# A change to a kernel

A Trainium2 kernel in Tile. Each change is traced through the code before it is run; then its result is given, and at the end why.

## The inputs

From the reference program:

~~~python
D_MODEL = 2048
BATCH = 1
SEQ = 256
DEPTH = 2
GRID_W = 64
CTX_LEN = 256
D_MIX = D_MODEL
SGU_WIDTH = D_MIX // 2
SGU_GROUPS = 8
SGU_GROUP_DIM = SGU_WIDTH // SGU_GROUPS
CHUNK = 128
ATTN_WIDTH = D_MIX - SGU_WIDTH
HEAD_DIM = 128
N_Q_HEADS = ATTN_WIDTH // HEAD_DIM
N_KV_HEADS = 2
KV_WIDTH = N_KV_HEADS * HEAD_DIM
Q_BLOCK = 128
ROPE_THETA = 10000.0
EPS = 1e-6
SPLIT_POINTS = (
    SGU_WIDTH,
    2 * SGU_WIDTH,
    3 * SGU_WIDTH,
    3 * SGU_WIDTH + ATTN_WIDTH,
    3 * SGU_WIDTH + ATTN_WIDTH + KV_WIDTH,
    3 * SGU_WIDTH + ATTN_WIDTH + 2 * KV_WIDTH,
)
KV_START = SPLIT_POINTS[3]
KV_END = SPLIT_POINTS[5]
D_IN = SPLIT_POINTS[5] + ATTN_WIDTH
kernel_name = "hybrid_sgu_gqa_prefix_dit_block"
_drawn_inputs = setup_inputs
def setup_inputs(seed: int = 0) -> dict:
    key = jax.random.key(seed)
    ks = jax.random.split(key, 16)
    f32 = jnp.float32
    nrm = lambda k, shape: jax.random.normal(k, shape, f32)
    return {
        "x": nrm(ks[0], (BATCH, SEQ, D_MODEL)),
        "c": nrm(ks[1], (BATCH, D_MODEL)),
        "ctx": nrm(ks[2], (BATCH, CTX_LEN, D_MODEL)),
        "c_ctx": nrm(ks[3], (D_MODEL,)),
        "norm_w": 1.0 + 0.02 * nrm(ks[4], (DEPTH, D_MODEL)),
        "w_mod": 0.5 * D_MODEL ** -0.5 * nrm(ks[5], (DEPTH, D_MODEL, 3 * D_MODEL)),
        "b_mod": 0.01 * nrm(ks[6], (DEPTH, 3 * D_MODEL)),
        "w_in": D_MODEL ** -0.5 * nrm(ks[7], (DEPTH, D_MODEL, D_IN)),
        "w_sgu": CHUNK ** -0.5 * nrm(ks[8], (DEPTH, SGU_GROUPS, CHUNK, CHUNK)),
        "b_sgu": 1.0 + 0.02 * nrm(ks[9], (DEPTH, SGU_GROUPS, CHUNK)),
        "v_norm_w": 1.0 + 0.02 * nrm(ks[10], (DEPTH, SGU_GROUPS, SGU_GROUP_DIM)),
        "q_norm_w": 1.0 + 0.02 * nrm(ks[11], (DEPTH, HEAD_DIM)),
        "k_norm_w": 1.0 + 0.02 * nrm(ks[12], (DEPTH, HEAD_DIM)),
        "w_out": D_MIX ** -0.5 * nrm(ks[13], (DEPTH, D_MIX, D_MODEL)),
    }
def setup_inputs(seed=0):
    import zlib
    import numpy as np
    out = dict(_drawn_inputs(seed))
    spreads = {}
    factors = {'ctx': 5.516,
     'norm_w': 8.0,
     'b_mod': 6.729,
     'b_sgu': 8.0,
     'v_norm_w': 8.0,
     'q_norm_w': 8.0,
     'k_norm_w': 8.0}
    for name, (base, spread) in spreads.items():
        noise = np.random.default_rng([zlib.crc32(name.encode()), seed]).standard_normal(out[name].shape)
        drawn = base * np.exp(spread * noise) if base else spread * noise
        out[name] = __import__('jax').numpy.asarray(drawn.astype(out[name].dtype))
    for name, factor in factors.items():
        out[name] = (out[name] * factor).astype(out[name].dtype)
    return out
~~~

## The kernel

This version passes the check below.

~~~python
from contextlib import ExitStack
import concourse.bass as bass
import concourse.tile as tile
from concourse import mybir
from concourse._compat import with_exitstack
F32 = mybir.dt.float32
F32R = mybir.dt.float32r
AF = mybir.ActivationFunctionType
ALU = mybir.AluOpType
AX = mybir.AxisListType
PSUM = bass.MemoryType.PSUM
P = 128
D = 2048
KT = D // P
SEQ = 256
CTX = 256
NTOK = SEQ + CTX
D_IN = 5632
EPS = 1e-6
HD = 128
NLAT = SEQ // P
NT = NTOK // P
PE_MODS = 9
NHELD = 3
WAVE = [{2: (0,), 5: (1,), 8: (2,), 11: (3,), 12: (4,)}, {0: (0,), 3: (1,), 5: (2,), 7: (3,), 9: (4,)},
        {0: (0,), 2: (1,), 4: (2,), 6: (3,), 7: (4,)}]
LAT = (0, 1)
CTXT = (2, 3)
@with_exitstack
def mixer_kernel(ctx: ExitStack, tc: tile.TileContext, a, out):
    nc = tc.nc
    V, S, G, T = nc.vector, nc.scalar, nc.gpsimd, nc.tensor
    cp = ctx.enter_context(tc.tile_pool(name="const", bufs=1))
    u8 = ctx.enter_context(tc.tile_pool(name="u8", bufs=13))
    rawp = ctx.enter_context(tc.tile_pool(name="rawp", bufs=3))
    hlp = ctx.enter_context(tc.tile_pool(name="hlp", bufs=3))
    sp = ctx.enter_context(tc.tile_pool(name="small", bufs=2))
    accp = ctx.enter_context(tc.tile_pool(name="accp", bufs=4, space=PSUM))
    modp = ctx.enter_context(tc.tile_pool(name="modp", bufs=1, space=PSUM))
    msp = ctx.enter_context(tc.tile_pool(name="msp", bufs=3, space=PSUM))
    ctx.enter_context(tc.manual_schedule(engines={mybir.EngineType.PE}))
    cnt = [0]
    def nm(s):
        cnt[0] += 1
        return f"{s}_{cnt[0]}"
    def big(shape, dt=F32, s="big"):
        return u8.tile(shape, dt, tag="u8", name=nm(s))
    def ptile(shape, dt, s="pt"):
        return u8.tile(shape, dt, tag="pt", name=nm(s), bufs=2)
    def misc(s="ms"):
        return msp.tile([P, 512], F32, tag="ms", name=nm(s))
    def const(shape, s, dt=F32):
        return cp.tile(shape, dt, tag=s, name=nm(s))
    def small(shape, tag, dt=F32, bufs=None):
        kw = {} if bufs is None else {"bufs": bufs}
        return sp.tile(shape, dt, tag=tag, name=nm(tag), **kw)
    def t2(shape, s, dt=F32):
        return sp.tile(shape, dt, tag="t2", name=nm(s), bufs=8)
    def view(ap, pat, **kw):
        return ap.rearrange(pat, **kw)
    cc = const([P, KT, 2], "cc")
    nc.sync.dma_start(out=cc, in_=a["cc"])
    xT = []
    for g in range(4):
        t_ = big([P, 4, NTOK], s="xT")
        nc.sync.dma_start(out=t_, in_=view(a["xT"][4 * g * P:(4 * g + 4) * P], "(k p) t -> p k t", p=P))
        xT.append(t_)
    ident = const([P, P], "ident")
    G.dma_start(out=ident, in_=a["ident"])
    sel = const([P, 2], "sel")
    G.dma_start(out=sel, in_=a["sel"])
    ones = const([P, P], "ones")
    V.memset(ones, 1.0)
    nhalf = const([P, 16], "nhalf")
    V.memset(nhalf, -0.5)
    sc = const([P, KT, 32], "sc")
    V.memset(sc, 0.0)
    S.activation(sc[:, :, 0:2], cc, AF.Silu)
    def load_bc(dst, row):
        nc.sync.dma_start(out=dst, in_=row.partition_broadcast(P))
    def layer_consts(l):
        L = {"l": l}
        bm = const([P, 3 * KT], f"bm{l}")
        nc.sync.dma_start(out=bm, in_=a["bmt"][l])
        nw = const([P, KT], f"nw{l}")
        nc.sync.dma_start(out=nw, in_=a["nwt"][l])
        b1 = const([P, KT], f"b1{l}")
        V.tensor_scalar(out=b1, in0=bm[:, KT:2 * KT], scalar1=1.0, scalar2=None, op0=ALU.add)
        L["bm"], L["nw"], L["b1"] = bm, nw, b1
        for key in "ABG":
            L[key] = const([P, KT, 2], f"mod{key}{l}")
        return L
    def layer_consts2(l, L):
        vn = const([P, 8], "vn")
        nc.sync.dma_start(out=vn, in_=a["vnt"][l])
        L["vn"] = vn
        cs = t2([P, 2, 2, HD], "cs")
        nc.sync.dma_start(out=cs, in_=a["cossin"])
        for key, wname, scl in (("k", "k_norm_w", None), ("q", "q_norm_w", HD ** -0.5)):
            w = const([P, HD], "w" + key)
            load_bc(w, a[wname][l])
            if scl is not None:
                V.tensor_scalar(out=w, in0=w, scalar1=scl, scalar2=None, op0=ALU.mult)
            C = const([P, NLAT, HD], "C" + key)
            Sn = const([P, NLAT, HD], "S" + key)
            wb = view(w, "p (o d) -> p o d", o=1).broadcast_to([P, NLAT, HD])
            V.tensor_tensor(out=C, in0=cs[:, 0], in1=wb, op=ALU.mult)
            ws4 = view(w, "p (x h d) -> p x h d", x=2, h=2)
            for h in range(2):
                for n in range(NLAT):
                    V.tensor_tensor(
                        out=view(Sn[:, n], "p (x h d) -> p x h d", x=2, h=2)[:, :, h],
                        in0=view(cs[:, 1, n], "p (x h d) -> p x h d", x=2, h=2)[:, :, h],
                        in1=ws4[:, :, 1 - h], op=ALU.mult)
            L["w" + key], L["C" + key], L["S" + key] = w, C, Sn
    def raw_piece(W, col0, g):
        r = rawp.tile([P, 4, 512], F32, tag="raw", name=nm("raw"))
        nc.sync.dma_start(
            out=r, in_=view(W[4 * g * P:(4 * g + 4) * P, col0:col0 + 512], "(k p) n -> p k n", p=P))
        return r
    def split_piece(rs):
        n = rs.shape[1]
        hi = hlp.tile([P, 2, 512], F32R, tag="hi", name=nm("hi"))[:, :n]
        lo = hlp.tile([P, 2, 512], F32R, tag="lo", name=nm("lo"))[:, :n]
        S.copy(hi, rs)
        V.tensor_tensor(out=lo, in0=rs, in1=hi.bitcast(F32), op=ALU.subtract)
        return hi, lo
    def split_pieces(r):
        return [split_piece(r[:, 2 * s:2 * s + 2, :]) for s in range(2)]
    OFF = {"shift": 0, "scale": D, "gate": 2 * D}
    def mod_items(L, parts, on_pe, streams=(0, 1)):
        st = {}
        nb = sum(n for _, _, n in parts)
        wd = nb * P
        def load(g):
            def f():
                r = rawp.tile([P, 4, 512], F32, tag="raw", name=nm("raw"))
                o = 0
                for kind, kt, n in parts:
                    c0 = OFF[kind] + kt * P
                    nc.sync.dma_start(
                        out=r[:, :, o:o + n * P],
                        in_=view(a["w_mod"][L["l"], 4 * g * P:(4 * g + 4) * P, c0:c0 + n * P],
                                 "(k p) n -> p k n", p=P))
                    o += n * P
                st[g] = r
            return f
        def compute(g):
            def f():
                r = st[g]
                if g == 0:
                    if on_pe:
                        st["ps"] = modp.tile([P, 512], F32, tag="mod", name=nm("mod"))
                    else:
                        st["acc"] = {s: t2([P, 512], "macc") for s in streams}
                for j in range(4):
                    kt = 4 * g + j
                    if on_pe:
                        T.matmul(st["ps"][32 * j:32 * j + 32, :wd], sc[:, kt, :], r[:, j, :wd],
                                 start=(g == 0), stop=(g == 3))
                        continue
                    for s in streams:
                        acc = st["acc"][s]
                        if kt == 0:
                            V.tensor_scalar(out=acc, in0=r[:, j, :], scalar1=sc[:, kt, s:s + 1], scalar2=None,
                                            op0=ALU.mult)
                        else:
                            V.scalar_tensor_tensor(out=acc, in0=r[:, j, :], scalar=sc[:, kt, s:s + 1], in1=acc,
                                                   op0=ALU.mult, op1=ALU.add)
                if g == 3 and on_pe:
                    st["part"] = t2([P, 512], "part")[:, :wd]
                    V.tensor_copy(st["part"], st["ps"][:, :wd])
            return f
        def finish():
            p2 = view(misc("ab")[:, 0:8], "p (j c) -> p j c", c=2)
            for j in range(nb):
                js = slice(j * P, (j + 1) * P)
                if on_pe:
                    T.matmul(p2[:, j, :], st["part"][:, js], sel, start=True, stop=True)
                else:
                    for s in streams:
                        T.matmul(p2[:, j, s:s + 1], st["acc"][s][:, js], ones[:, 0:1], start=True, stop=True)
            s0, s1 = streams[0], streams[-1] + 1
            o = 0
            for kind, kt, n in parts:
                src = p2[:, o:o + n, s0:s1]
                o += n
                ks = slice(kt, kt + n)
                def bc(t_, off=0):
                    return view(t_[:, off + kt:off + kt + n], "p (j o) -> p j o", o=1).broadcast_to([P, n, s1 - s0])
                if kind == "shift":
                    V.tensor_tensor(out=L["B"][:, ks, s0:s1], in0=src, in1=bc(L["bm"]), op=ALU.add)
                elif kind == "scale":
                    A_ = L["A"][:, ks, s0:s1]
                    V.tensor_tensor(out=A_, in0=src, in1=bc(L["b1"]), op=ALU.add)
                    V.tensor_tensor(out=A_, in0=A_, in1=bc(L["nw"]), op=ALU.mult)
                else:
                    V.tensor_tensor(out=L["G"][:, ks, s0:s1], in0=src, in1=bc(L["bm"], 2 * KT), op=ALU.add)
        return [load(g) for g in range(4)], [compute(g) for g in range(4)], finish
    def ab_items(L, kt, n, on_pe):
        return mod_items(L, [("shift", kt, n), ("scale", kt, n)], on_pe)
    def gate_items(L, kt, on_pe, streams=(0, 1)):
        return mod_items(L, [("gate", kt, 4)], on_pe, streams)
    tasks = []
    def spawn(gen, wait=0):
        tasks.append([gen, wait])
    def tick():
        for t in list(tasks):
            if t[1] > 0:
                t[1] -= 1
                continue
            try:
                t[1] = (next(t[0]) or 1) - 1
            except StopIteration:
                tasks.remove(t)
    def drain_task(gen):
        for _ in gen:
            pass
    def mod_task(items, k):
        prev = None
        for ld, cmp_, fin in items:
            for g in range(4):
                ld[g]()
                yield k - 2
                if prev:
                    prev[0]()
                    yield 2
                    if prev[1]:
                        prev[1]()
                else:
                    yield 2
                prev = (cmp_[g], fin if g == 3 else None)
        prev[0]()
        yield 2
        prev[1]()
    def three(ps, lh, rh, first, last):
        (lhi, llo), (rhi, rlo) = lh, rh
        T.matmul(ps, lhi, rhi, start=first, stop=False)
        T.matmul(ps, lhi, rlo, start=False, stop=False)
        T.matmul(ps, llo, rhi, start=False, stop=last)
    class Job:
        def __init__(self, W, col0, kind, n, operand, evac, order=(0, 1, 2, 3), pre=None, post=None):
            self.W, self.col0, self.kind, self.n = W, col0, kind, n
            self.operand, self.evac, self.order = operand, evac, order
            self.pre, self.post = pre, post
            self.ps = {}
        def units(self, i, pc):
            kt0 = 4 * self.order[i // 2] + 2 * (i % 2)
            first, last = i == 0, i == 7
            if self.kind == "tok":
                for tt in self.n:
                    if first:
                        self.ps[tt] = accp.tile([P, 512], F32, tag="acc", name=nm("acc"))
                    for k in range(2):
                        three(self.ps[tt], self.operand(kt0 + k, tt), (pc[0][:, k, :], pc[1][:, k, :]),
                              first and k == 0, last and k == 1)
                    if last:
                        self.evac(tt, self.ps[tt])
                    yield
                return
            for fb in range(4):
                if first:
                    self.ps[fb] = accp.tile([P, 512], F32, tag="acc", name=nm("acc"))
                ps = self.ps[fb][:, :self.n]
                fs = slice(fb * P, (fb + 1) * P)
                for k in range(2):
                    three(ps, (pc[0][:, k, fs], pc[1][:, k, fs]), self.operand(kt0 + k),
                          first and k == 0, last and k == 1)
                if last:
                    self.evac(fb, ps)
                if self.n == NTOK or fb % 2:
                    yield
    LOOK = 2
    class Stream:
        def __init__(self, jobs):
            self.jobs = jobs
            self.seq = [(j, i) for j in jobs for i in range(8)]
            self.raw, self.pcs, self.nr, self.ns = {}, {}, 0, 0
        def ahead(self, n):
            while self.ns < min(n + LOOK + 1, len(self.seq)):
                while self.nr < min(self.ns + 4, len(self.seq)):
                    j, i = self.seq[self.nr]
                    if i % 2 == 0:
                        self.raw[self.nr // 2] = raw_piece(j.W, j.col0, j.order[i // 2])
                    self.nr += 1
                r = self.raw[self.ns // 2]
                h = self.ns % 2
                self.pcs[self.ns] = split_piece(r[:, 2 * h:2 * h + 2, :])
                self.ns += 1
        def run(self, first, last):
            for n in range(first, last):
                self.ahead(n)
                j, i = self.seq[n]
                if i == 0 and j.pre:
                    j.pre()
                for _ in j.units(i, self.pcs[n]):
                    tick()
                if i == 7 and j.post:
                    j.post()
    def rstd_of(ss, n, mean_n):
        r = small([P, 16], "rs", bufs=12)[:, :n]
        V.tensor_scalar(out=r, in0=ss, scalar1=1.0 / mean_n, scalar2=EPS, op0=ALU.mult, op1=ALU.add)
        G.tensor_tensor(out=r, in0=r, in1=nhalf[:, :n], op=ALU.pow)
        return r
    def bc_last(ap, n, w):
        return view(ap, "p (h o) -> p h o", o=1).broadcast_to([P, n, w])
    def head_norm(q, n):
        sq = t2([P, 512], "sq")[:, :n * HD]
        S.activation(view(sq, "p (h d) -> p h d", h=n), q, AF.Square)
        ss = small([P, 16], "ss", bufs=12)[:, :n]
        V.tensor_reduce(out=ss, in_=view(sq, "p (h d) -> p h d", h=n), axis=AX.X, op=ALU.add)
        r = rstd_of(ss, n, HD)
        V.tensor_tensor(out=q, in0=q, in1=bc_last(r, n, HD), op=ALU.mult)
    def norm_rope(L, key, q, n, tt):
        head_norm(q, n)
        if tt >= NLAT:
            wb = view(L["w" + key], "p (o d) -> p o d", o=1).broadcast_to([P, n, HD])
            V.tensor_tensor(out=q, in0=q, in1=wb, op=ALU.mult)
            return
        C = view(L["C" + key][:, tt], "p (o d) -> p o d", o=1).broadcast_to([P, n, HD])
        tm = t2([P, 512], "sq")[:, :n * HD]
        t2v = view(tm, "p (h x e d) -> p h x e d", h=n, x=2, e=2)
        qv = view(q, "p h (x e d) -> p h x e d", x=2, e=2)
        Sv = view(L["S" + key][:, tt], "p (o x e d) -> p o x e d", o=1, x=2, e=2)
        for e in range(2):
            V.tensor_tensor(out=t2v[:, :, :, e], in0=qv[:, :, :, 1 - e],
                            in1=Sv[:, :, :, e].broadcast_to([P, n, 2, 32]), op=ALU.mult)
        V.tensor_tensor(out=q, in0=q, in1=C, op=ALU.mult)
        V.tensor_tensor(out=q, in0=q, in1=view(tm, "p (h d) -> p h d", h=n), op=ALU.add)
    def evac_split(hi, lo, ps):
        S.copy(hi, ps)
        V.tensor_tensor(out=lo, in0=ps, in1=hi.bitcast(F32), op=ALU.subtract)
    def attention_task(L, kv, qa, units, done, pace):
        kT = big([P, 2, 2, NTOK], F32R, s="kT")
        kh = [view(kv[:, tt, 0:256], "p (h d) -> p h d", h=2) for tt in range(NT)]
        for tt in range(NT):
            norm_rope(L, "k", kh[tt], 2, tt)
            yield 2
        vs = big([P, 2, NT, 256], F32R, s="vs")
        for tt in range(NT):
            ps = misc("kt")
            for h in range(2):
                T.transpose(out=ps[:, h * P:(h + 1) * P], in_=kh[tt][:, h, :], identity=ident)
            ts = slice(tt * P, (tt + 1) * P)
            evac_split(kT[:, 0, :, ts], kT[:, 1, :, ts], view(ps[:, :256], "p (h d) -> p h d", h=2))
            evac_split(vs[:, 0, tt], vs[:, 1, tt], kv[:, tt, 256:])
            if tt == 0:
                norm_rope(L, "q", qa[units[0][0]][:, units[0][1]], 4, units[0][1])
            yield 1
        pairs = [(hf, tt, pr) for hf, tt in units for pr in range(2)]
        def queries(hf, tt, pr):
            ps = misc("qt")
            for i in range(2):
                T.transpose(out=ps[:, i * P:(i + 1) * P], in_=qa[hf][:, tt, 2 * pr + i, :], identity=ident)
            qT = [small([P, 2, P], f"qT{i}", F32R) for i in range(2)]
            evac_split(qT[0], qT[1], view(ps[:, :256], "p (h d) -> p h d", h=2))
            return qT
        def keys(tt):
            k0 = 0 if tt < NLAT else SEQ
            return k0, NTOK - k0, (NTOK - k0) // P
        def scores(hf, tt, qT, i):
            k0, nk, _ = keys(tt)
            s_ = misc("s")[:, :nk]
            three(s_, (qT[0][:, i], qT[1][:, i]), (kT[:, 0, hf, k0:], kT[:, 1, hf, k0:]), True, True)
            nmx = small([P, 1], "nmx", bufs=4)
            V.tensor_reduce(out=nmx, in_=s_, axis=AX.X, op=ALU.max, negate=True)
            p_ = small([P, 512], "p")[:, :nk]
            sm = small([P, 1], "sm", bufs=4)
            S.activation(p_, s_, AF.Exp, bias=nmx, accum_out=sm)
            V.reciprocal(sm, sm)
            V.tensor_scalar(out=p_, in0=p_, scalar1=sm, scalar2=None, op0=ALU.mult)
            return p_
        def turn(tt, p_, pt, i):
            _, nk, nkt = keys(tt)
            tp = misc("tp")
            for c in range(nkt):
                T.transpose(out=tp[:, c * P:(c + 1) * P], in_=p_[:, c * P:(c + 1) * P], identity=ident)
            evac_split(pt[:, 0, :nkt, i, :], pt[:, 1, :nkt, i, :], view(tp[:, :nk], "p (c q) -> p c q", c=nkt))
        def values(hf, tt, pr, pt):
            k0, _, nkt = keys(tt)
            o = misc("o")
            vc = slice(hf * HD, (hf + 1) * HD)
            for c in range(nkt):
                kt_ = k0 // P + c
                three(o[:, :256], (vs[:, 0, kt_, vc], vs[:, 1, kt_, vc]),
                      (view(pt[:, 0, c], "p h q -> p (h q)"), view(pt[:, 1, c], "p h q -> p (h q)")),
                      c == 0, c == nkt - 1)
            S.copy(qa[hf][:, tt, 2 * pr:2 * pr + 2, :], view(o[:, :256], "p (h q) -> p h q", h=2))
        yield 1
        qT = queries(*pairs[0])
        yield 2
        prev = None
        for n, (hf, tt, pr) in enumerate(pairs):
            pt = ptile([P, 2, 4, 2, P], F32R)
            p0 = scores(hf, tt, qT, 0)
            if pr == 0 and n + 2 < len(pairs):
                nh, nt_, _ = pairs[n + 2]
                norm_rope(L, "q", qa[nh][:, nt_], 4, nt_)
            yield pace[0]
            if prev:
                turn(*prev[1])
            yield pace[1]
            p1 = scores(hf, tt, qT, 1)
            if n + 1 < len(pairs):
                qT = queries(*pairs[n + 1])
            yield pace[2]
            turn(tt, p0, pt, 0)
            if prev:
                values(*prev[0])
            yield pace[3]
            prev = ((hf, tt, pr, pt), (tt, p1, pt, 1))
        yield 1
        turn(*prev[1])
        yield 2
        values(*prev[0])
        done.append(True)
    def gate_evac(func, buf, ntok):
        def f(fb, ps):
            t_ = t2([P, 512], "act")[:, :ntok]
            S.activation(t_, ps, func)
            b = buf[:, :, fb, :]
            V.tensor_tensor(out=b, in0=b, in1=view(t_, "p (n q) -> p n q", q=P), op=ALU.mult)
        return f
    def to_mix(buf, ntok, mk=big):
        hi = mk([P, 4, ntok], F32R, s="mh")
        lo = mk([P, 4, ntok], F32R, s="ml")
        for fb in range(4):
            b = buf[:, :, fb, :]
            h_ = view(hi[:, fb], "p (n q) -> p n q", q=P)
            S.copy(h_, b)
            V.tensor_tensor(out=view(lo[:, fb], "p (n q) -> p n q", q=P), in0=b, in1=h_.bitcast(F32),
                            op=ALU.subtract)
        return hi, lo
    def sgu_v(L, buf, hf, nt):
        def f(tt, ps):
            b = buf[:, tt]
            S.activation(b, view(ps, "p (g d) -> p g d", g=4), AF.Gelu_apprx_tanh)
            head_norm(b, 4)
        return f
    def sgu_consts(l, hf):
        ws = const([P, 4, P], "ws")
        G.dma_start(out=ws, in_=a["wst"][l][:, 4 * hf:4 * hf + 4, :])
        bs = const([P, 4, P], "bs")
        load_bc(view(bs, "p g t -> p (g t)"), view(a["b_sgu"][l, 4 * hf:4 * hf + 4], "g t -> (g t)"))
        return ws, bs
    def sgu_task(L, buf, hf, nt):
        ws, bs = sgu_consts(L["l"], hf)
        yield 5
        for g in range(4):
            gg = 4 * hf + g
            ps = misc("sg")[:, :nt * P]
            for tt in range(nt):
                T.matmul(ps[:, tt * P:(tt + 1) * P], buf[:, tt, g, :], ws[:, g, :], start=True, stop=True)
            V.scalar_tensor_tensor(
                out=buf[:, :, g, :], in0=view(ps, "p (n q) -> p n q", q=P), scalar=L["vn"][:, gg:gg + 1],
                in1=view(bs[:, g, :], "p (o q) -> p o q", o=1).broadcast_to([P, nt, P]),
                op0=ALU.mult, op1=ALU.add)
            yield 1
    def rows_diag(p1, nt):
        r = rstd_of(p1[:, :nt], nt, D)
        dg = t2([P, 512], "dg")
        for t in range(nt):
            V.tensor_scalar(out=dg[:, t * P:(t + 1) * P], in0=ident, scalar1=r[:, t:t + 1], scalar2=None,
                            op0=ALU.mult)
        return dg
    def rows_bc(dg, nt):
        pb = misc("rsb")
        for t in range(nt):
            ts = slice(t * P, (t + 1) * P)
            T.matmul(pb[:, ts], ones, dg[:, ts], start=True, stop=True)
        return pb[:, :nt * P]
    def rstd_rows(sums, n):
        nt = n // P
        p1 = misc("rs1")
        for t in range(nt):
            T.matmul(p1[:, t:t + 1], sums[:, t * P:(t + 1) * P], ones[:, 0:1], start=True, stop=True)
        return rows_bc(rows_diag(p1, nt), nt)
    def add_square(acc, xs, first):
        if first:
            S.activation(acc, xs, AF.Square)
            return
        q_ = t2([P, 512], "q2")[:, :xs.shape[-1]]
        S.activation(q_, xs, AF.Square)
        V.tensor_tensor(out=acc, in0=acc, in1=q_, op=ALU.add)
    def modulate(L, kt, stream, xs, rb, hi, lo):
        sl = slice(stream, stream + 1)
        t_ = t2([P, 512], "hm")[:, :xs.shape[-1]]
        V.scalar_tensor_tensor(out=t_, in0=xs, scalar=L["A"][:, kt, sl], in1=rb, op0=ALU.mult, op1=ALU.mult)
        S.activation(hi, t_, AF.Identity, bias=L["B"][:, kt, sl])
        V.scalar_tensor_tensor(out=lo, in0=t_, scalar=L["B"][:, kt, sl], in1=hi.bitcast(F32),
                               op0=ALU.add, op1=ALU.subtract)
    U0, VS0, ZA0, Q0, KV0, ZB0 = 0, 1024, 2048, 3072, 4096, 4608
    LATS, CTXS = slice(0, SEQ), slice(SEQ, NTOK)
    L0 = layer_consts(0)
    GROUPS = [(0,), (1,)] + [(k, k + 1) for k in range(2, KT, 2)]
    mods = [ab_items(L0, g[0], len(g), True) for g in GROUPS]
    for g in range(3):
        mods[0][0][g]()
    sums0 = t2([P, 512], "sums")
    for kt in range(KT):
        add_square(sums0, xT[kt // 4][:, kt % 4, :], kt == 0)
    rb0 = t2([P, 512], "rb")
    S.copy(rb0, rstd_rows(sums0, NTOK))
    for g in range(4):
        if g == 3:
            mods[0][0][g]()
        mods[0][1][g]()
    mods[0][2]()
    H = [None] * KT
    kv0 = big([P, NT, 512], s="kv")
    qa0 = [big([P, NT, 4, P], s="qa") for _ in range(2)]
    dst0 = [(KV0, kv0)] + [(Q0 + 512 * i, view(qa0[i], "p n h d -> p n (h d)")) for i in range(2)]
    hg = None
    for gi, grp in enumerate(GROUPS):
        n = len(grp)
        for kt in grp:
            if kt % 4 == 0:
                hg = (big([P, 4, NTOK], F32R, s="hh"), big([P, 4, NTOK], F32R, s="hl"))
            H[kt] = (hg[0][:, kt % 4, :], hg[1][:, kt % 4, :])
            for s, ts in ((0, LATS), (1, CTXS)):
                modulate(L0, kt, s, xT[kt // 4][:, kt % 4, ts], rb0[:, ts], H[kt][0][:, ts], H[kt][1][:, ts])
        pcs = []
        r = big([P, 4, 512], s="raw")
        for ci, (c0, _) in enumerate(dst0):
            if ci == 2:
                r = rawp.tile([P, 4, 512], F32, tag="raw", name=nm("raw"))
            rs = r[:, 2 * (ci % 2):2 * (ci % 2) + n, :]
            nc.sync.dma_start(
                out=rs, in_=view(a["w_in"][0, grp[0] * P:(grp[0] + n) * P, c0:c0 + 512], "(k p) n -> p k n", p=P))
            pcs.append(split_piece(rs))
        nxt = mods[gi + 1] if gi + 1 < len(GROUPS) else None
        if nxt:
            for f in nxt[0]:
                f()
        sched = WAVE[min(gi, len(WAVE) - 1)]
        for u in range(3 * NT + 1):
            if nxt:
                for f in sched.get(u, ()):
                    (nxt[2] if f == 4 else nxt[1][f])()
            if u == 3 * NT:
                break
            ci, tt = divmod(u, NT)
            dst = dst0[ci][1]
            ps = accp.tile([P, 512], F32, tag="acc", name=nm("acc"))
            ts = slice(tt * P, (tt + 1) * P)
            for kk, kt in enumerate(grp):
                three(ps, (H[kt][0][:, ts], H[kt][1][:, ts]), (pcs[ci][0][:, kk, :], pcs[ci][1][:, kk, :]),
                      kk == 0, kk == n - 1)
            if gi == 0:
                S.copy(dst[:, tt], ps)
            else:
                V.tensor_tensor(out=dst[:, tt], in0=ps, in1=dst[:, tt], op=ALU.add)
        if gi == 2:
            layer_consts2(0, L0)
            L1 = layer_consts(1)
    def rhs0(kt):
        return H[kt]
    def lhs0(kt, tt):
        ts = slice(tt * P, (tt + 1) * P)
        return H[kt][0][:, ts], H[kt][1][:, ts]
    w0 = a["w_in"][0]
    S2, MIX, done0 = [None, None], {}, []
    spawn(attention_task(L0, kv0, qa0, [(hf, tt) for hf in range(2) for tt in range(NT)], done0, (1, 1, 1, 2)))
    spawn(mod_task([ab_items(L1, 2 * c, 2, c < PE_MODS) for c in range(8)]
                   + [gate_items(L0, 4 * c, PE_MODS > 8) for c in range(4)], 7))
    def sgu_job0(hf):
        def pre():
            S2[hf] = big([P, NT, 4, P], s="s2")
        def post():
            spawn(sgu_task(L0, S2[hf], hf, NT))
        return Job(w0, VS0 + 512 * hf, "tok", range(NT), lhs0,
                   lambda tt, ps: sgu_v(L0, S2[hf], hf, NT)(tt, ps), pre=pre, post=post)
    def gate_job0(col0, func, buf, post=None):
        return Job(w0, col0, "feat", NTOK, rhs0, lambda fb, ps: gate_evac(func, buf(), NTOK)(fb, ps), post=post)
    def mix_post(g, buf, mk=big):
        def f():
            assert done0
            MIX[g] = to_mix(buf(), NTOK, mk)
        return f
    def mix0(kt):
        return MIX[kt // 4][0][:, kt % 4, :], MIX[kt // 4][1][:, kt % 4, :]
    x1 = [[None, None], [None, None]]
    sums1 = []
    def load_x1():
        MIX[1] = to_mix(S2[1], NTOK)
        sums1.append(view(t2([P, 512], "sums1"), "p (s t) -> p s t", s=2))
        for s, ts in ((0, LATS), (1, CTXS)):
            for i in range(2):
                x1[s][i] = big([P, 8, SEQ], s="x1")
                G.dma_start(out=x1[s][i], in_=view(a["xT"][8 * i * P:(8 * i + 8) * P, ts], "(k p) t -> p k t", p=P))
    def resid(L, kt, s, ps):
        xs = x1[s][kt // 8][:, kt % 8, :]
        V.scalar_tensor_tensor(out=xs, in0=ps, scalar=L["G"][:, kt, s:s + 1], in1=xs, op0=ALU.mult, op1=ALU.add)
        return xs
    def resid_sq(kt, s, ps):
        add_square(sums1[0][:, s], resid(L0, kt, s, ps), kt == 0)
    def out_job0(cn):
        def ev(fb, ps):
            for s, ts in ((0, LATS), (1, CTXS)):
                resid_sq(4 * cn + fb, s, ps[:, ts])
        return Job(a["w_out"][0], 512 * cn, "feat", NTOK, mix0, ev, order=(2, 3, 0, 1),
                   post=(lambda: layer_consts2(1, L1)) if cn == 0 else None)
    GELU, SILU = AF.Gelu_apprx_tanh, AF.Silu
    jobs = [
        sgu_job0(0),
        gate_job0(U0, GELU, lambda: S2[0]),
        gate_job0(ZA0, SILU, lambda: S2[0]),
        gate_job0(ZB0, SILU, lambda: qa0[0], mix_post(2, lambda: qa0[0], ptile)),
        gate_job0(ZB0 + 512, SILU, lambda: qa0[1], mix_post(3, lambda: qa0[1])),
        sgu_job0(1),
        gate_job0(U0 + 512, GELU, lambda: S2[1], mix_post(0, lambda: S2[0])),
        gate_job0(ZA0 + 512, SILU, lambda: S2[1], load_x1),
        out_job0(0), out_job0(1), out_job0(2), out_job0(3),
    ]
    w1 = a["w_in"][1]
    h1 = [None, None]
    qkv1 = {}
    def rhs1(kt):
        return h1[0][kt // 8][:, kt % 8, :], h1[0][2 + kt // 8][:, kt % 8, :]
    def lhs1(kt, tt):
        hh = h1[tt // NLAT]
        ts = slice((tt % NLAT) * P, (tt % NLAT + 1) * P)
        return hh[kt // 8][:, kt % 8, ts], hh[2 + kt // 8][:, kt % 8, ts]
    def q_job1(hf):
        def pre():
            if hf == 0:
                qkv1["q"] = big([P, 2, NLAT, 4, P], s="qa")
        def ev(tt, ps):
            S.copy(view(qkv1["q"][:, hf, tt], "p h d -> p (h d)"), ps)
        return Job(w1, Q0 + 512 * hf, "tok", LAT, lhs1, ev, pre=pre)
    done1, S3, MX = [], [], {}
    def kv_pre1():
        qkv1["kv"] = big([P, NT, 512], s="kv")
    def kv_post1():
        q = qkv1["q"]
        spawn(attention_task(L1, qkv1["kv"], [q[:, 0], q[:, 1]], [(hf, tt) for hf in range(2) for tt in LAT], done1, (2, 1, 2, 3)))
    def sgu_job1(hf):
        def pre():
            if hf == 0:
                S3.append(big([P, 2, NLAT, 4, P], s="s2"))
            else:
                spawn(mod_task([gate_items(L1, 4 * c, False, (0,)) for c in range(4)], 7))
        def post():
            spawn(sgu_task(L1, S3[0][:, hf], hf, NLAT))
        return Job(w1, VS0 + 512 * hf, "tok", LAT, lhs1,
                   lambda tt, ps: sgu_v(L1, S3[0][:, hf], hf, NLAT)(tt, ps), pre=pre, post=post)
    def gate_job1(col0, func, buf, g=None):
        def post():
            if g is None:
                return
            assert g < 2 or done1
            MX[g] = to_mix(buf(), SEQ)
        return Job(w1, col0, "feat", SEQ, rhs1, lambda fb, ps: gate_evac(func, buf(), SEQ)(fb, ps), post=post)
    def mix1(kt):
        return MX[kt // 4][0][:, kt % 4, :], MX[kt // 4][1][:, kt % 4, :]
    def out_job1(cn):
        def ev(fb, ps):
            kt = 4 * cn + fb
            nc.sync.dma_start(out=out[kt * P:(kt + 1) * P, :], in_=resid(L1, kt, 0, ps))
        return Job(a["w_out"][1], 512 * cn, "feat", SEQ, mix1, ev)
    jobs += [q_job1(0), q_job1(1), Job(w1, KV0, "tok", range(NT), lhs1,
                                      lambda tt, ps: S.copy(qkv1["kv"][:, tt], ps), pre=kv_pre1, post=kv_post1)]
    for hf in range(2):
        jobs += [sgu_job1(hf), gate_job1(U0 + 512 * hf, GELU, lambda hf=hf: S3[0][:, hf]),
                 gate_job1(ZA0 + 512 * hf, SILU, lambda hf=hf: S3[0][:, hf], hf)]
    jobs += [gate_job1(ZB0 + 512 * hf, SILU, lambda hf=hf: qkv1["q"][:, hf], 2 + hf) for hf in range(2)]
    jobs += [out_job1(cn) for cn in range(4)]
    st = Stream(jobs)
    n3 = 8 * 11
    st.run(0, n3)
    pl = [[accp.tile([P, 512], F32, tag="acc", name=nm("acc")) for _ in range(2)] for _ in range(2)]
    def last_unit(n, s, ts):
        _, i = st.seq[n]
        kt0 = 4 * (2, 3, 0, 1)[i // 2] + 2 * (i % 2)
        pc = st.pcs[n]
        for fb in range(4):
            o_ = pl[s][fb // 2][:, (fb % 2) * SEQ:(fb % 2 + 1) * SEQ]
            fs = slice(fb * P, (fb + 1) * P)
            for k in range(2):
                m = mix0(kt0 + k)
                three(o_, (pc[0][:, k, fs], pc[1][:, k, fs]), (m[0][:, ts], m[1][:, ts]),
                      i == 0 and k == 0 and fb % 2 == 0, i == 7 and k == 1 and fb % 2 == 1)
            if fb % 2:
                tick()
    def next_task(s):
        if s:
            yield 8
        for fb in range(4):
            resid_sq(12 + fb, s, pl[s][fb // 2][:, (fb % 2) * SEQ:(fb % 2 + 1) * SEQ])
        yield 6 if s else 2
        p1 = misc("rs1")
        for t in range(NLAT):
            T.matmul(p1[:, t:t + 1], sums1[0][:, s, t * P:(t + 1) * P], ones[:, 0:1], start=True, stop=True)
        dg = rows_diag(p1, NLAT)
        yield 2
        rb = t2([P, 512], "rb1")[:, :SEQ]
        S.copy(rb, rows_bc(dg, NLAT))
        hs = [None] * 4
        h1[s] = hs
        for kt in range(KT):
            if kt % 8 == 0:
                hs[kt // 8] = big([P, 8, SEQ], F32R, s="h1")
                hs[2 + kt // 8] = big([P, 8, SEQ], F32R, s="h1")
            modulate(L1, kt, s, x1[s][kt // 8][:, kt % 8, :], rb, hs[kt // 8][:, kt % 8, :],
                     hs[2 + kt // 8][:, kt % 8, :])
            if kt > 1:
                yield 1
    both = ((0, LATS), (1, CTXS))
    for n in range(n3, n3 + 8 - NHELD):
        st.ahead(n)
        for s, ts in both:
            last_unit(n, s, ts)
    for s, ts in both:
        for n in range(n3 + 8 - NHELD, n3 + 8):
            st.ahead(n)
            last_unit(n, s, ts)
        spawn(next_task(s))
    while h1[0] is None:
        tick()
    st.run(n3 + 8, len(st.seq))
    assert not tasks
def _layout(inputs):
    import numpy as np
    f = lambda k: np.ascontiguousarray(inputs[k])
    x, c, ctx, c_ctx = f("x"), f("c"), f("ctx"), f("c_ctx")
    per_part = lambda v, n: np.ascontiguousarray(v.reshape(v.shape[0], n, P).transpose(0, 2, 1))
    ar = {}
    ar["xT"] = np.ascontiguousarray(np.concatenate([x.reshape(SEQ, D), ctx.reshape(CTX, D)], axis=0).T)
    ar["cc"] = np.ascontiguousarray(np.stack([c.reshape(KT, P).T, c_ctx.reshape(KT, P).T], axis=-1))
    ar["w_mod"], ar["w_in"], ar["w_out"] = f("w_mod"), f("w_in"), f("w_out")
    b_mod = f("b_mod")
    ar["bmt"] = per_part(b_mod, 3 * KT)
    ar["nwt"] = per_part(f("norm_w"), KT)
    ar["wst"] = np.ascontiguousarray(f("w_sgu").transpose(0, 3, 1, 2))
    ar["b_sgu"] = f("b_sgu")
    ar["vnt"] = np.ascontiguousarray(f("v_norm_w").transpose(0, 2, 1))
    ar["q_norm_w"], ar["k_norm_w"] = f("q_norm_w"), f("k_norm_w")
    ar["ident"] = np.eye(P, dtype=np.float32)
    sel = np.zeros((P, 2), np.float32)
    for j in range(4):
        for s in range(2):
            sel[32 * j + s, s] = 1.0
    ar["sel"] = sel
    half = HD // 4
    inv = np.float32(10000.0) ** (-np.arange(0, HD // 2, 2, dtype=np.float32) / np.float32(HD // 2))
    t = np.arange(SEQ)
    ang_r = (t // 64).astype(np.float32)[:, None] * inv[None, :]
    ang_c = (t % 64).astype(np.float32)[:, None] * inv[None, :]
    ang = np.concatenate([ang_r, ang_r, ang_c, ang_c], axis=-1)
    sign = np.concatenate([-np.ones(half), np.ones(half), -np.ones(half), np.ones(half)]).astype(np.float32)
    cs = np.stack([np.cos(ang), np.sin(ang) * sign]).astype(np.float32)
    ar["cossin"] = np.ascontiguousarray(cs.reshape(2, NLAT, P, HD).transpose(2, 0, 1, 3))
    return ar
def kernel(**inputs):
    import numpy as np
    import concourse.bacc as bacc
    from concourse.bass_utils import run_bass_kernel_spmd
    nc = bacc.Bacc("TRN2", target_bir_lowering=False, num_devices=1)
    arrays, a = {}, {}
    for k, v in _layout(inputs).items():
        arrays["in_" + k] = v
        a[k] = nc.dram_tensor("in_" + k, v.shape, mybir.dt.from_np(v.dtype), kind="ExternalInput").ap()
    out = nc.dram_tensor("out", (D, SEQ), F32, kind="ExternalOutput").ap()
    with tile.TileContext(nc) as tc:
        mixer_kernel(tc, a, out)
    r = run_bass_kernel_spmd(nc, [arrays], core_ids=[0])
    return np.ascontiguousarray(r.results[0]["out"].T).reshape(1, SEQ, D)
~~~

## The check

Each version is built for the chip and then run in the instruction-level simulator with its race detector on. The run must end, and the outputs must be finite and agree with the reference within bounds. A version can fail by a data race, a semaphore race, a deadlock, NaN or inf, wrong values, a read of memory that it has not written, or a refusal by the build. The simulator fills memory that was never written with NaN and refuses most reads of bytes that still belong to an earlier tile. Tile gives a tile its slot at its first write; tiles of one tag take their slots in the order in which the code first writes them, while other ready work may be reordered; a deadlock over slots is found when the kernel is built.

## Change 1, to the kernel above

~~~diff
--- before.py
+++ after.py
@@ -20,7 +20,6 @@
 HD = 128
 NLAT = SEQ // P
 NT = NTOK // P
-PE_MODS = 9
 NHELD = 3
 WAVE = [{2: (0,), 5: (1,), 8: (2,), 11: (3,), 12: (4,)}, {0: (0,), 3: (1,), 5: (2,), 7: (3,), 9: (4,)},
         {0: (0,), 2: (1,), 4: (2,), 6: (3,), 7: (4,)}]
@@ -55,7 +54,7 @@
         kw = {} if bufs is None else {"bufs": bufs}
         return sp.tile(shape, dt, tag=tag, name=nm(tag), **kw)
     def t2(shape, s, dt=F32):
-        return sp.tile(shape, dt, tag="t2", name=nm(s), bufs=8)
+        return sp.tile(shape, dt, tag="t2", name=nm(s), bufs=5)
     def view(ap, pat, **kw):
         return ap.rearrange(pat, **kw)
     cc = const([P, KT, 2], "cc")
@@ -125,82 +124,78 @@
         S.copy(hi, rs)
         V.tensor_tensor(out=lo, in0=rs, in1=hi.bitcast(F32), op=ALU.subtract)
         return hi, lo
-    def split_pieces(r):
-        return [split_piece(r[:, 2 * s:2 * s + 2, :]) for s in range(2)]
-    OFF = {"shift": 0, "scale": D, "gate": 2 * D}
-    def mod_items(L, parts, on_pe, streams=(0, 1)):
+    def mod_items(L, kt0, n):
         st = {}
-        nb = sum(n for _, _, n in parts)
-        wd = nb * P
+        wd = 2 * n * P
         def load(g):
             def f():
-                r = rawp.tile([P, 4, 512], F32, tag="raw", name=nm("raw"))
-                o = 0
-                for kind, kt, n in parts:
-                    c0 = OFF[kind] + kt * P
+                st[g] = rawp.tile([P, 4, 512], F32, tag="raw", name=nm("raw"))
+                for o, c0 in ((0, kt0 * P), (n * P, D + kt0 * P)):
                     nc.sync.dma_start(
-                        out=r[:, :, o:o + n * P],
-                        in_=view(a["w_mod"][L["l"], 4 * g * P:(4 * g + 4) * P, c0:c0 + n * P],
-                                 "(k p) n -> p k n", p=P))
-                    o += n * P
-                st[g] = r
+                        out=st[g][:, :, o:o + n * P],
+                        in_=view(a["w_mod0"][4 * g * P:(4 * g + 4) * P, c0:c0 + n * P], "(k p) n -> p k n", p=P))
             return f
         def compute(g):
             def f():
-                r = st[g]
                 if g == 0:
-                    if on_pe:
-                        st["ps"] = modp.tile([P, 512], F32, tag="mod", name=nm("mod"))
-                    else:
-                        st["acc"] = {s: t2([P, 512], "macc") for s in streams}
+                    st["ps"] = modp.tile([P, 512], F32, tag="mod", name=nm("mod"))
                 for j in range(4):
-                    kt = 4 * g + j
-                    if on_pe:
-                        T.matmul(st["ps"][32 * j:32 * j + 32, :wd], sc[:, kt, :], r[:, j, :wd],
-                                 start=(g == 0), stop=(g == 3))
-                        continue
-                    for s in streams:
-                        acc = st["acc"][s]
-                        if kt == 0:
-                            V.tensor_scalar(out=acc, in0=r[:, j, :], scalar1=sc[:, kt, s:s + 1], scalar2=None,
-                                            op0=ALU.mult)
-                        else:
-                            V.scalar_tensor_tensor(out=acc, in0=r[:, j, :], scalar=sc[:, kt, s:s + 1], in1=acc,
-                                                   op0=ALU.mult, op1=ALU.add)
-                if g == 3 and on_pe:
+                    T.matmul(st["ps"][32 * j:32 * j + 32, :wd], sc[:, 4 * g + j, :], st[g][:, j, :wd],
+                             start=(g == 0), stop=(g == 3))
+                if g == 3:
                     st["part"] = t2([P, 512], "part")[:, :wd]
                     V.tensor_copy(st["part"], st["ps"][:, :wd])
             return f
         def finish():
             p2 = view(misc("ab")[:, 0:8], "p (j c) -> p j c", c=2)
-            for j in range(nb):
-                js = slice(j * P, (j + 1) * P)
-                if on_pe:
-                    T.matmul(p2[:, j, :], st["part"][:, js], sel, start=True, stop=True)
-                else:
-                    for s in streams:
-                        T.matmul(p2[:, j, s:s + 1], st["acc"][s][:, js], ones[:, 0:1], start=True, stop=True)
-            s0, s1 = streams[0], streams[-1] + 1
-            o = 0
-            for kind, kt, n in parts:
-                src = p2[:, o:o + n, s0:s1]
-                o += n
-                ks = slice(kt, kt + n)
-                def bc(t_, off=0):
-                    return view(t_[:, off + kt:off + kt + n], "p (j o) -> p j o", o=1).broadcast_to([P, n, s1 - s0])
-                if kind == "shift":
-                    V.tensor_tensor(out=L["B"][:, ks, s0:s1], in0=src, in1=bc(L["bm"]), op=ALU.add)
-                elif kind == "scale":
-                    A_ = L["A"][:, ks, s0:s1]
-                    V.tensor_tensor(out=A_, in0=src, in1=bc(L["b1"]), op=ALU.add)
-                    V.tensor_tensor(out=A_, in0=A_, in1=bc(L["nw"]), op=ALU.mult)
-                else:
-                    V.tensor_tensor(out=L["G"][:, ks, s0:s1], in0=src, in1=bc(L["bm"], 2 * KT), op=ALU.add)
+            for j in range(2 * n):
+                T.matmul(p2[:, j, :], st["part"][:, j * P:(j + 1) * P], sel, start=True, stop=True)
+            mod_ab(L, p2[:, :n], p2[:, n:2 * n], kt0, n)
         return [load(g) for g in range(4)], [compute(g) for g in range(4)], finish
-    def ab_items(L, kt, n, on_pe):
-        return mod_items(L, [("shift", kt, n), ("scale", kt, n)], on_pe)
-    def gate_items(L, kt, on_pe, streams=(0, 1)):
-        return mod_items(L, [("gate", kt, 4)], on_pe, streams)
+    def bc_s(t_, o, n, ns):
+        return view(t_[:, o:o + n], "p (j o) -> p j o", o=1).broadcast_to([P, n, ns])
+    def mod_ab(L, shift, scale, kt0, n):
+        ks = slice(kt0, kt0 + n)
+        V.tensor_tensor(out=L["B"][:, ks], in0=shift, in1=bc_s(L["bm"], kt0, n, 2), op=ALU.add)
+        V.tensor_tensor(out=L["A"][:, ks], in0=scale, in1=bc_s(L["b1"], kt0, n, 2), op=ALU.add)
+        V.tensor_tensor(out=L["A"][:, ks], in0=L["A"][:, ks], in1=bc_s(L["nw"], kt0, n, 2), op=ALU.mult)
+    def mod_task(row0, ng, ns, pace, finish):
+        part = small([P, 32, 2, 4], "mpart", bufs=1)
+        junk = modp.tile([P, 512], F32, tag="mod", name=nm("junk"))
+        seq = [(q, g) for q in range(4) for g in range(ng)]
+        def load(q, g):
+            r = rawp.tile([P, 4, 512], F32, tag="raw", name=nm("raw"))
+            r0 = row0 + 512 * g
+            nc.sync.dma_start(out=r, in_=view(a["w_modt"][r0:r0 + 512, 512 * q:512 * q + 512],
+                                              "(b p) k -> p b k", p=P))
+            return r
+        r = None
+        for i, (q, g) in enumerate(seq):
+            if r is None:
+                r = load(q, g)
+            if g == 0:
+                scb = small([P, 2, 512], "scb", bufs=1)
+                G.dma_start(out=view(scb, "p s k -> p (s k)"), in_=a["ccr"][q].partition_broadcast(P))
+                S.activation(scb, scb, AF.Silu)
+                yield 4
+            nxt = load(*seq[i + 1]) if i + 1 < len(seq) else None
+            yield pace - 4
+            for b_ in range(4):
+                for s_ in range(ns):
+                    V.scalar_tensor_tensor(
+                        out=junk, in0=r[:, b_, :], scalar=1.0, in1=scb[:, s_, :], op0=ALU.mult, op1=ALU.mult,
+                        accum_out=part[:, 4 * g + b_, s_, q:q + 1])
+                yield 1
+            r = nxt
+        tot = small([P, 32, 2], "mtot", bufs=1)[:, :4 * ng, :ns]
+        V.tensor_reduce(out=tot, in_=part[:, :4 * ng, :ns, :], axis=AX.X, op=ALU.add)
+        finish(tot)
+    def mod_gate(L, ns):
+        return lambda tot: V.tensor_tensor(out=L["G"][:, :, 0:ns], in0=tot, in1=bc_s(L["bm"], 2 * KT, KT, ns),
+                                           op=ALU.add)
+    def mod_l1(row0, pace0, pace1):
+        yield from mod_task(0, 4, 2, pace0, mod_gate(L0, 2))
+        yield from mod_task(row0, 8, 2, pace1, lambda tot: mod_ab(L1, tot[:, :KT], tot[:, KT:], 0, KT))
     tasks = []
     def spawn(gen, wait=0):
         tasks.append([gen, wait])
@@ -216,23 +211,6 @@
     def drain_task(gen):
         for _ in gen:
             pass
-    def mod_task(items, k):
-        prev = None
-        for ld, cmp_, fin in items:
-            for g in range(4):
-                ld[g]()
-                yield k - 2
-                if prev:
-                    prev[0]()
-                    yield 2
-                    if prev[1]:
-                        prev[1]()
-                else:
-                    yield 2
-                prev = (cmp_[g], fin if g == 3 else None)
-        prev[0]()
-        yield 2
-        prev[1]()
     def three(ps, lh, rh, first, last):
         (lhi, llo), (rhi, rlo) = lh, rh
         T.matmul(ps, lhi, rhi, start=first, stop=False)
@@ -493,7 +471,7 @@
     LATS, CTXS = slice(0, SEQ), slice(SEQ, NTOK)
     L0 = layer_consts(0)
     GROUPS = [(0,), (1,)] + [(k, k + 1) for k in range(2, KT, 2)]
-    mods = [ab_items(L0, g[0], len(g), True) for g in GROUPS]
+    mods = [mod_items(L0, g[0], len(g)) for g in GROUPS]
     for g in range(3):
         mods[0][0][g]()
     sums0 = t2([P, 512], "sums")
@@ -561,8 +539,7 @@
     w0 = a["w_in"][0]
     S2, MIX, done0 = [None, None], {}, []
     spawn(attention_task(L0, kv0, qa0, [(hf, tt) for hf in range(2) for tt in range(NT)], done0, (1, 1, 1, 2)))
-    spawn(mod_task([ab_items(L1, 2 * c, 2, c < PE_MODS) for c in range(8)]
-                   + [gate_items(L0, 4 * c, PE_MODS > 8) for c in range(4)], 7))
+    spawn(mod_l1(D, 7, 7))
     def sgu_job0(hf):
         def pre():
             S2[hf] = big([P, NT, 4, P], s="s2")
@@ -639,7 +616,7 @@
             if hf == 0:
                 S3.append(big([P, 2, NLAT, 4, P], s="s2"))
             else:
-                spawn(mod_task([gate_items(L1, 4 * c, False, (0,)) for c in range(4)], 7))
+                spawn(mod_task(3 * D, 4, 1, 7, mod_gate(L1, 1)))
         def post():
             spawn(sgu_task(L1, S3[0][:, hf], hf, NLAT))
         return Job(w1, VS0 + 512 * hf, "tok", LAT, lhs1,
@@ -727,7 +704,12 @@
     ar = {}
     ar["xT"] = np.ascontiguousarray(np.concatenate([x.reshape(SEQ, D), ctx.reshape(CTX, D)], axis=0).T)
     ar["cc"] = np.ascontiguousarray(np.stack([c.reshape(KT, P).T, c_ctx.reshape(KT, P).T], axis=-1))
-    ar["w_mod"], ar["w_in"], ar["w_out"] = f("w_mod"), f("w_in"), f("w_out")
+    ar["w_in"], ar["w_out"] = f("w_in"), f("w_out")
+    w_mod = f("w_mod")
+    ar["w_mod0"] = np.ascontiguousarray(w_mod[0, :, :2 * D])
+    ar["w_modt"] = np.ascontiguousarray(np.concatenate([w_mod[0, :, 2 * D:].T, w_mod[1].T]))
+    ar["ccr"] = np.ascontiguousarray(
+        np.stack([c.reshape(4, D // 4), c_ctx.reshape(4, D // 4)], axis=1).reshape(4, D // 2))
     b_mod = f("b_mod")
     ar["bmt"] = per_part(b_mod, 3 * KT)
     ar["nwt"] = per_part(f("norm_w"), KT)
~~~

### Trace

1. Hunks in order.
 - `PE_MODS` goes.
 - `t2` drops from `bufs=8` to `bufs=5`.
 - `split_pieces`, `OFF`, `ab_items` and `gate_items` go. `mod_items` now handles only layer 0 shift and scale from `w_mod0`, through PSUM tag `mod` and a `t2` "part" tile.
 - `bc_s` and `mod_ab` are new.
 - A new `mod_task` uses small tags `mpart`, `scb` and `mtot` (`bufs=1`), a PSUM `junk` tile of tag `mod`, tag `raw`, and DRAM `w_modt` and `ccr`.
 - `mod_gate` and `mod_l1` are new; the old `mod_task` goes.
 - `mods` is built with the new signature.
 - Two spawns change: `mod_l1(D, 7, 7)` at the start of the stream, and `mod_task(3 * D, 4, 1, 7, mod_gate(L1, 1))` in `sgu_job1(1)`.
 - `_layout` adds `w_mod0`, `w_modt` and `ccr`.

2. Removed names. Do any uses remain? `mods` uses `mod_items`, both spawns use new functions, and `split_pieces` had no caller. `a["w_mod"]` is no longer read. This closes.

3. Layout of `w_modt`. It is layer 0 gate (rows 0..2047), then layer 1 shift (2048..4095), scale (4096..6143) and gate (6144..8191). `mod_task(0, 4, ...)` reads rows 0..2047. `row0 = D` with `ng=8` reads 2048..6143, so `tot[:, :KT]` is shift and `tot[:, KT:]` is scale, in the argument order of `mod_ab`. `3 * D` is 6144. Block b, partition p is feature 128b+p, which matches `bmt`. `w_mod0` columns `kt0 * P` and `D + kt0 * P` are shift and scale. The indices agree.

4. `ccr`. `c.reshape(4, 512)` and `c_ctx.reshape(4, 512)` stacked on axis 1 give (4, 2, 512), then (4, 1024). Row q broadcast is s=0 latent quarter, s=1 context quarter. The columns `512 * q` of `w_modt` meet the same quarter. `S.activation(scb, scb, AF.Silu)` runs in place after the DMA. The product is right.

5. Vector instruction. `in0` is the raw tile in SBUF, `in1` is `scb` in SBUF, both starting at partition 0; `out=junk` is fp32 in PSUM, 512 elements, one bank; `accum_out` is one fp32 column. A 4-byte VectorE write to PSUM is allowed by the Trainium skill's PSUM page. Every `part` column used is written: 4g+b covers 0..15 or 0..31, s covers `ns`, and q covers 0..3. With `ns=1` the reduction reads only `:1`. Whether `accum_out` here adds is not shown in the printed lines; it is taken as a sum.

6. Slots. `modp` has one slot: the last `st["ps"]` is read by `V.tensor_copy` before the stream starts, and each `junk` is superseded only after its task's instructions. On tag `raw`, a mod task keeps two tiles, and its older tile is consumed by vector work that depends only on earlier tiles and `scb`. `scb` q waits for the readers of `scb` q-1, whose raw tiles are earlier. No cycle shows.

7. Can `t2` at five slots stall? In the waves, `rb0` is long-lived and the `part`, `hm`, `cs` tiles are short. In the stream, `sums1` is long-lived, plus up to two `rb1`; `sq`, `act`, `q2`, `hm`, `dg`, `cs` each end without needing a later `t2` tile. The old two `macc` tiles are gone. Five appear enough. Space falls: 3 × 2048 bytes leave, while 4096 + 1024 + 256 come in.

8. The tasks are generators, so a result exists in program order only after enough `tick()` calls. How long is `mod_l1`? Each (q, g) takes `yield pace - 4` = 3 plus four `yield 1`, or 7; each g == 0 adds 4. The gate part is 16·7 + 4·4 = 128 ticks. The shift/scale part is 32·7 + 16 = 240. Its finish runs in tick 369.

9. First reader of layer 0 `G`: `out_job0(0)`, unit 7, after 8·32 + 28 = 284 ticks. The write at tick 129 precedes it. First reader of L1 `A` and `B`: `next_task(0)`. Eleven jobs give 88·4 = 352 ticks, five units over both streams give 5·2·2 = 20, and stream 0's last three give 6, so it spawns after tick 378. 369 is earlier. This one is tight but holds.

10. The same count for layer 1 `G`. The task is spawned in `sgu_job1(1)`'s `pre`, with `ng=4`, `ns=1`, pace 7: again 16·7 + 16 = 128 ticks, and `finish(tot)` runs in tick 129 after the spawn. It writes all 16 columns at once, `out=L["G"][:, :, 0:ns]`.
 Ticks after the spawn:
 - `sgu_job1(1)` is "tok" over `LAT`, 2 yields per unit, 16 in all.
 - `gate_job1(U0 + 512)` has n = 256, so `if self.n == NTOK or fb % 2` yields twice per unit: 16.
 - `ZA0 + 512` adds 16, and the two `ZB0` jobs add 32. The sum is 80.
 - `out_job1(0)` units 0..6 add 14, reaching 94.
 Unit 7, fb = 0 then calls `self.evac(fb, ps)`, which runs `resid(L1, 0, 0, ps)` with `scalar=L["G"][:, kt, s:s + 1]`.

11. Is there another writer of that tile before tick 94? `layer_consts(1)` only allocates it: `L[key] = const([P, KT, 2], f"mod{key}{l}")`, with no memset. `mod_l1` writes `L0`'s `G` and `L1`'s `A` and `B`. So none. `out_job1(1)` reads near tick 110 and `out_job1(2)` near 126, also before 129. The removed code issued one finish per four columns: the first at about tick 35, the others near 63, 91 and 114, ahead of reads at 94, 110, 126 and 142. The new single finish loses that.

12. Could the scheduler move the write ahead of the read? The dependency is derived from traced order: the read comes first, the write would be ordered after it, and no data edge makes the read wait for a value. The read meets a tile with no writer.

13. Weighing. Layout, operands, slots and the first two deadlines hold. The layer 1 gate misses its deadline by 35 ticks on every schedule, since the order is fixed at trace time. NaN in the output would be only its consequence. The forecast is a read of the layer 1 gate tile `modG1` before anything has written it.

Verdict before the run: it reads memory that it has not written, or goes out of bounds (chance of passing: 4 in 100).

### Result

The version read memory that it had not written, or went out of bounds.

~~~text
RuntimeError: Attempt to read data for sbuf tensor modG1_152_665 (id: 111) accessed memory that's uninitialized
~~~

## Trying a fix

Step 10 found this fault. `modG1_152_665` is the layer 1 gate tile, `L["G"]`, read by `resid` in `out_job1(0)` after 94 ticks, while `finish(tot)` needs tick 129. Pace 5 would still need 96, so the task has to be spawned earlier.

~~~diff
--- before.py
+++ after.py
@@ -616,5 +616,4 @@
             if hf == 0:
                 S3.append(big([P, 2, NLAT, 4, P], s="s2"))
-            else:
                 spawn(mod_task(3 * D, 4, 1, 7, mod_gate(L1, 1)))
         def post():
~~~

Spawning in `sgu_job1(0)` adds three jobs of 16 ticks: the first gate read then follows 142 ticks, and the write still comes in tick 129, a margin of 13. `mod_l1` ended in tick 369, so the single slots `mpart`, `scb`, `mtot` and `junk` are free. The new risk is the longer overlap with layer 1 attention, but `mod_task` takes no `t2` tile and tile sizes do not change. A value error hidden by the first fault remains possible, though unlikely. Chance of passing: 88 in 100.

The patched version passed the check.

The run confirms that the gate write now precedes its first read, and that the longer overlap with layer 1 attention built and ran in the simulator; the patched version was not run on a chip. "the task has to be spawned earlier" is false: with pace 5, `yield 1` for `yield 4` gives 16·5 + 4 = 84 ticks. The patch cures the fault, keeps the whole change and gives up the later spawn's smaller overlap with attention.

## Why change 1 failed

Tile derives dependences from the order in which the code traces the accesses: outside a run-time loop, a write traced after a read cannot feed it, and the read does not wait for that write. Before the change, one finish per four columns kept each write ahead of its read from the same spawn point. A chip would be harmed: it would scale by whatever bytes the tile's slot held, with no wait.

The trace in hindsight. The forecast was right. Steps 10 and 11 decided it; their counts hold, as do 284, 369 and 378 in steps 8 and 9.

Step 7 is false in "The old two `macc` tiles are gone": with `PE_MODS` 9 only the layer 1 gates used that path, with streams `(0,)`, so there was one `macc` tile per item. Its "Five appear enough" was an estimate; the patched version's pass, with five slots, settles that no slot deadlock or space refusal arises. The same pass settles step 5's doubt on `accum_out`, as far as the simulator goes.

To carry over. When work issued from generators is regrouped so that one finish at the end replaces several partial ones, count the ticks from spawn to that finish and to the first reader of every output, for each spawn separately.
